# A change to a kernel

A Trainium2 kernel in Tile for eight cores. Each change is traced through the code before it is run; then its result is given, and at the end why.

## The inputs

From the reference program:

~~~python
D_MODEL = 1024
BATCH = 1
SEQ = 256
DEPTH = 2
N_HEADS = 16
HEAD_DIM = D_MODEL // N_HEADS
MOBA_BLOCK = 256
MOBA_TOPK = 3
Q_CHUNK = 32
ROPE_THETA = 10000.0
RWKV_HEAD = 64
RWKV_HEADS = D_MODEL // RWKV_HEAD
DECAY_LORA = 64
AAA_LORA = 64
GATE_LORA = 128
LNX_EPS = 64e-5
D_FF = ((8 * D_MODEL // 3 + 127) // 128) * 128
CONV_WIDTH = 3
N_MIXERS = 2
N_ATTN_LAYERS = (DEPTH + N_MIXERS - 1) // N_MIXERS
N_RWKV_LAYERS = DEPTH // N_MIXERS
RMS_EPS = 1e-6
kernel_name = 'moba_rwkv7_convffn_hybrid'
_first_inputs = setup_float32
_narrow_inputs = setup_float32
~~~

The reference program's inputs, by name, type and shape, before any split over the cores:

~~~text
x: bfloat16 [1, 256, 1024]
norm_mix: bfloat16 [2, 1024]
norm_ffn: bfloat16 [2, 1024]
norm_final: bfloat16 [1024]
attn_w_qkv: bfloat16 [1, 1024, 3072]
attn_w_o: bfloat16 [1, 1024, 1024]
rwkv_mu: bfloat16 [1, 6, 1024]
rwkv_w_rkv: bfloat16 [1, 3, 1024, 1024]
rwkv_w0: bfloat16 [1, 1024]
rwkv_w1: bfloat16 [1, 1024, 64]
rwkv_w2: bfloat16 [1, 64, 1024]
rwkv_a0: bfloat16 [1, 1024]
rwkv_a1: bfloat16 [1, 1024, 64]
rwkv_a2: bfloat16 [1, 64, 1024]
rwkv_g1: bfloat16 [1, 1024, 128]
rwkv_g2: bfloat16 [1, 128, 1024]
rwkv_k_k: bfloat16 [1, 1024]
rwkv_k_a: bfloat16 [1, 1024]
rwkv_r_k: bfloat16 [1, 16, 64]
rwkv_lnx_w: bfloat16 [1, 1024]
rwkv_lnx_b: bfloat16 [1, 1024]
rwkv_w_o: bfloat16 [1, 1024, 1024]
ffn_w_gate: bfloat16 [2, 1024, 2816]
ffn_w_up: bfloat16 [2, 1024, 2816]
ffn_conv_w: bfloat16 [2, 3, 2816]
ffn_conv_b: bfloat16 [2, 2816]
ffn_w_down: bfloat16 [2, 2816, 1024]
~~~

## The kernel

This version passes the check below.

~~~python
import contextlib
import itertools
import math
import ml_dtypes
import numpy as np
import concourse.bass as bass
from concourse import mybir
BF = mybir.dt.bfloat16
F32 = mybir.dt.float32
HF = mybir.dt.float16
I32 = mybir.dt.int32
ALU = mybir.AluOpType
ACTF = mybir.ActivationFunctionType
AX = mybir.AxisListType
CORES = ("core_a", "core_b", "hbm")
S, D, FL = 256, 1024, 352
KT = 8
MT = ((0, 128), (128, 128), (256, 96))
HS = 64.0
XS = 16.0
KAPPA = math.exp(-0.5)
def input_shard_spec():
    return {
        "attn_w_o": (None, None, CORES),
        "rwkv_w_rkv": (None, None, None, CORES),
        "rwkv_w0": (None, CORES),
        "rwkv_w2": (None, None, CORES),
        "rwkv_a0": (None, CORES),
        "rwkv_a2": (None, None, CORES),
        "rwkv_g2": (None, None, CORES),
        "rwkv_k_k": (None, CORES),
        "rwkv_k_a": (None, CORES),
        "rwkv_r_k": (None, CORES, None),
        "rwkv_lnx_w": (None, CORES),
        "rwkv_lnx_b": (None, CORES),
        "rwkv_w_o": (None, None, CORES),
        "ffn_w_gate": (None, None, CORES),
        "ffn_w_up": (None, None, CORES),
        "ffn_conv_w": (None, None, CORES),
        "ffn_conv_b": (None, CORES),
        "ffn_w_down": (None, None, CORES),
    }
def _constants():
    p = np.arange(128)
    d = p % 64
    inv = 1.0 / (10000.0 ** (np.arange(0, 64, 2, dtype=np.float32) / 64.0))
    ang = inv[d % 32][:, None] * np.arange(S, dtype=np.float32)[None, :]
    cos, sin = np.cos(ang), np.sin(ang)
    sign = np.where(d < 32, -1.0, 1.0)[:, None]
    rope = np.stack([cos, sign * sin], axis=1).astype(np.float16)
    eye = np.eye(128, dtype=np.float32)
    i, j = p[:, None], p[None, :]
    causal = np.where(j > i, np.float32(-1e30), np.float32(0.0))
    same64 = (i // 64) == (j // 64)
    j64, i64 = p[:, None] % 64, np.arange(64)[None, :]
    same16 = (j64 // 16) == (i64 // 16)
    e64 = (j64 == i64).astype(np.float32)
    cols = [
        eye,
        causal,
        same64.astype(np.float32),
        np.concatenate([(j64 < i64) & same16, (i64 < j64) & same16], axis=1).astype(np.float32),
        np.concatenate([(i64 < j64) & ~same16, e64 - 1.0 / 64], axis=1).astype(np.float32),
        np.concatenate([j64 < i64, j64 <= i64], axis=1).astype(np.float32),
        np.concatenate([e64, e64], axis=1),
    ]
    names = ["same64", "ul16", "locen", "mk", "eye64r"]
    return np.concatenate(cols, axis=1).astype(ml_dtypes.bfloat16), names, rope
def kernel(tc, ins, outs):
    nc = tc.nc
    out = outs[0]
    V, A, G, T = nc.vector, nc.scalar, nc.gpsimd, nc.tensor
    cb_np, cnames, rope_np = _constants()
    with tc.sbuf_pool(name="w", bufs=1) as W, tc.psum_pool(name="ps", bufs=8) as PS:
        _body(tc, nc, ins, out, W, PS, V, A, G, T, cb_np, cnames, rope_np)
def _body(tc, nc, ins, out, W, PS, V, A, G, T, cb_np, cnames, rope_np):
    stack = contextlib.ExitStack()
    pools = [W]
    def phase(name):
        stack.close()
        pools[0] = stack.enter_context(tc.sbuf_pool(name=name, bufs=1, reuse_waits="tile"))
    def sb(name, shape, dt=BF, tag=None):
        return pools[0].tile(list(shape), dt, name=name, tag=tag or name)
    def wsb(name, shape, dt=BF, tag=None):
        return W.tile(list(shape), dt, name=name, tag=tag or name)
    def ps(name, dt=F32):
        return PS.tile([128, 512 if dt == F32 else 1024], dt, name=name, tag="ps")
    def mm(o, l, r, start=True, stop=True):
        return T.matmul(o, l, r, start=start, stop=stop)
    def act(o, i, f=ACTF.Copy, **k):
        return A.activation(o, i, f, **k)
    groups = [list(range(8))]
    pid = nc.sync.partition_id()
    pid128 = pid * 128
    phase("attn")
    x_sb = sb("x_sb", [128, 2, D])
    nc.scalar.dma_start(out=x_sb[:, 0, :], in_=ins["x"][0, 0:128, :])
    nc.scalar.dma_start(out=x_sb[:, 1, :], in_=ins["x"][0, 128:256, :])
    cb_d = nc.inline_tensor(cb_np, name="cbf")
    rope_d = nc.inline_tensor(rope_np, name="ropef")
    eyeh = wsb("eyeh", [128, 128], HF)
    eyeb = wsb("eyeb", [128, 128])
    eyef = wsb("eyef_t", [128, 128], F32)
    nc.sync.dma_start(out=eyeb[:], in_=cb_d[:, 0:128])
    nmr = wsb("nmr", [8, 128])
    nc.sync.dma_start(out=nmr[:], in_=ins["norm_mix"][0:1, :].rearrange("l (j p) -> (l j) p", p=128))
    cbt = wsb("cbt", [128, len(cnames), 128])
    C = {n: cbt[:, k, :] for k, n in enumerate(cnames)}
    eye = eyeb[:]
    C2 = {n: C[n] for n in ("mk", "eye64r")}
    C2["mk"] = C2["mk"].rearrange("p (a t) -> p a t", a=2)
    C["u16"], C["l16"] = C["ul16"][:, 0:64], C["ul16"][:, 64:128]
    C["lo16"], C["cen"] = C["locen"][:, 0:64], C["locen"][:, 64:128]
    C["uin"], C["eye64"] = C["mk"][:, 64:128], C["eye64r"][:, 0:64]
    zc = wsb("zc", [128, 2, 128])
    wqkv = sb("wqkv", [128, 3, KT, 128])
    rope = sb("rope", [128, 2, S], HF)
    def load_qkv(n):
        nc.sync.dma_start(
            out=wqkv[:, n, :, :],
            in_=ins["attn_w_qkv"][0, :, bass.ds(pid128 + n * D, 128)].rearrange("(j p) c -> p j c", p=128))
    load_qkv(0)
    load_qkv(1)
    nc.sync.dma_start(out=rope[:], in_=rope_d[:, :, :])
    load_qkv(2)
    nc.sync.dma_start(out=zc[:, 1, :], in_=cb_d[:, 128:256])
    xs = sb("xs", [128, 2, 128])
    wo = [wsb("wo0", [128, KT, 128]), wsb("wo1", [128, KT, 128])]
    wg = [wsb(f"wg{l}", [128, KT, FL]) for l in range(2)]
    wu = [wsb(f"wu{l}", [128, KT, FL]) for l in range(2)]
    wd = [wsb(f"wd{l}", [128, 8, 3, 128]) for l in range(2)]
    wall = wsb("wall", [128, KT, 640])
    l2 = wsb("l2", [128, 128])
    g2 = wsb("g2", [128, 128])
    gfin = wsb("gfin", [128, 128])
    def ld(out, in_, after=None):
        i = nc.sync.dma_start(out=out, in_=in_)
        if after is not None:
            tc.add_manual_dep(i.ins, after.ins.name,
                              mybir.DependencyInfo(mybir.DependencyClass.Sync, mybir.DependencyReason.DATA),
                              reason="pace the loads")
    def load_cb(after=None):
        ld(cbt[:], cb_d[:, 256:].rearrange("p (n c) -> p n c", c=128), after)
    def load_gu(l, after=None):
        ld(wg[l][:], ins["ffn_w_gate"][l, :, :].rearrange("(j p) c -> p j c", p=128), after)
        ld(wu[l][:], ins["ffn_w_up"][l, :, :].rearrange("(j p) c -> p j c", p=128), after)
    def load_down(l, after=None, ms=(0, 1, 2)):
        dv = ins["ffn_w_down"][l, :, :].rearrange("(r f) c -> f r c", r=8)
        for m in ms:
            o, w = MT[m]
            ld(wd[l][0:w, :, m, :], dv[o:o + w, :, :], after)
    def load_rkv(ns, after=None):
        for n in ns:
            c = (256, 128, 384)[n]
            ld(wall[:, :, c:c + 128], ins["rwkv_w_rkv"][0, n, :, :].rearrange("(j p) c -> p j c", p=128), after)
    def load_lora(after=None):
        for nme, c, n in (("rwkv_w1", 0, 64), ("rwkv_a1", 64, 64)):
            ld(wall[:, :, c:c + n], ins[nme][0, :, :].rearrange("(j p) c -> p j c", p=128), after)
    def load_g1(after=None):
        ld(wall[:, :, 512:640], ins["rwkv_g1"][0, :, :].rearrange("(j p) c -> p j c", p=128), after)
    def load_wo1(after=None):
        ld(wo[1][:], ins["rwkv_w_o"][0, :, :].rearrange("(j p) c -> p j c", p=128), after)
        ld(gfin[:], ins["norm_final"][bass.ds(pid128, 128)].partition_broadcast(128), after)
    vec = wsb("vec", [96, 128])
    vec2 = wsb("vec2", [8, FL])
    gv = wsb("gv", [4, 128])
    V.memset(vec[:], 0.0)
    V.memset(gv[:], 0.0)
    NR = {}
    row = 0
    def vrow(name, ap, n):
        nonlocal row
        nc.gpsimd.dma_start(out=vec[row:row + n, :], in_=ap)
        NR[name] = row
        row += n
    vrow("mu", ins["rwkv_mu"][0, :, :].rearrange("l (j p) -> (l j) p", p=128), 48)
    for nme in ("rwkv_w0", "rwkv_a0", "rwkv_k_k", "rwkv_k_a", "rwkv_lnx_w", "rwkv_lnx_b"):
        vrow(nme, ins[nme][:, :], 1)
    vrow("rwkv_r_k", ins["rwkv_r_k"][:, :, :].rearrange("a h n -> a (h n)"), 1)
    nc.gpsimd.dma_start(out=vec2[0:6, :], in_=ins["ffn_conv_w"][:, :, :].rearrange("l c p -> (l c) p"))
    nc.gpsimd.dma_start(out=vec2[6:8, :], in_=ins["ffn_conv_b"][:, :])
    load_gu(0)
    ld(xs[:], ins["x"][0, :, bass.ds(pid128, 128)].rearrange("(i p) c -> p i c", p=128))
    ld(wo[0][:], ins["attn_w_o"][0, :, :].rearrange("(j p) c -> p j c", p=128))
    ld(gv[0:1, :], ins["norm_ffn"][0:1, bass.ds(pid128, 128)])
    ld(gv[1:2, :], ins["norm_mix"][1:2, bass.ds(pid128, 128)])
    ld(gv[2:3, :], ins["norm_ffn"][1:2, bass.ds(pid128, 128)])
    def load_mix(after):
        load_down(0, after)
        load_lora(after)
        load_rkv((1,), after)
        load_cb(after)
        ld(l2[0:64, :], ins["rwkv_w2"][0, :, :], after)
        ld(l2[64:128, :], ins["rwkv_a2"][0, :, :], after)
        ld(g2[:], ins["rwkv_g2"][0, :, :], after)
    e_attn = wsb("e_attn", [128, 2, 8, 128], HF)
    e_h = [wsb(f"e_h{k}", [128, 2, 8, 128], HF) for k in range(3)]
    e_ss = [wsb(f"e_ss{k}", [8, S]) for k in range(3)]
    e_act = [[wsb(f"e_act{l}_{m}", [128, 8, S], HF) for m in range(3)] for l in range(2)]
    e_z = wsb("e_z", [128, 2, 8, 128], HF)
    e_fin = wsb("e_fin", [128, 2, 8, 65], F32)
    shared = [e_attn, e_fin, e_z] + e_h + e_ss + e_act[0] + e_act[1]
    with tc.collective(replica_groups=groups, shared_outs=[t[:] for t in shared], sems=21) as cc:
        sems = list(cc.sems)
        stack2 = contextlib.ExitStack()
        stack2.enter_context(tc.manual_schedule(
            engines={mybir.EngineType.PE, mybir.EngineType.Activation, mybir.EngineType.DVE, mybir.EngineType.Pool}))
        def send(dst, src, pat):
            s = sems.pop(0)
            inc = cc.remote_dma_broadcast_einops(dst, src, remote_sem=s, repeat=pat)
            cc.wait_inc(s, inc, acquire=[dst])
        def ag(dst, src):
            send(dst, src, "R p f -> S p R f")
        cst = wsb("cst", [128, 4], F32)
        V.memset(cst[:, 2:3], math.log(XS))
        V.memset(cst[:, 0:1], 1e-6)
        V.memset(cst[:, 1:2], 64e-5)
        V.memset(cst[:, 3:4], math.log(HS))
        def rsqrt(o, i, eps, scale=1.0, post=None):
            act(o, i, ACTF.Ln, scale=scale, bias=cst[:, eps:eps + 1])
            if post is None:
                act(o, o, ACTF.Exp, scale=-0.5)
            else:
                act(o, o, ACTF.Exp, scale=-0.5, bias=post)
        A.preload_act_table_set("natural_log_exp_and_others")
        wcount = itertools.count()
        zt = wsb("zt", [128, S], HF)
        V.memset(zt[:], 0.0)
        def warm(n, w=S):
            p = ps(f"warm{next(wcount)}")
            return [mm(p[:, 0:w], zt[:, 0:128], zt[:, 0:w]) for _ in range(n)]
        warm(10)
        V.memset(zc[:, 0, :], 0.0)
        ones = wsb("ones", [8, 128])
        V.memset(ones[:], 1.0)
        onesd = wsb("onesd", [128, 1])
        V.memset(onesd[:], 1.0 / D)
        nmt = ps("nmt", BF)
        T.transpose(nmt[:, 0:8], nmr[:], eyeb[0:8, 0:8])
        nm0 = wsb("nm0", [128, 8], F32)
        V.tensor_scalar(out=nm0[:], in0=nmt[:, 0:8], scalar1=1.0 / XS, scalar2=None, op0=ALU.mult)
        V.tensor_copy(eyef[:], eyeb[:])
        V.tensor_copy(eyeh[:], eyeb[:])
        gsel = wsb("gsel", [128, 3], F32)
        vc = wsb("vc", [128, 96], F32)
        vc2 = wsb("vc2", [128, 24], F32)
        def columns():
            vt = ps("vt", BF)
            T.transpose(vt[:, 0:96], vec[:], eye[0:96, 0:96])
            V.tensor_copy(vc[:], vt[:, 0:96])
            vt2 = ps("vt2", BF)
            for m, (o, w) in enumerate(MT):
                T.transpose(vt2[0:w, 8 * m:8 * m + 8], vec2[:, o:o + w], eye[0:8, 0:8])
            V.tensor_copy(vc2[:, 0:16], vt2[:, 0:16])
            V.tensor_copy(vc2[0:96, 16:24], vt2[0:96, 16:24])
            pgv = ps("pgv", BF)
            T.transpose(pgv[:, 0:4], gv[:], eye[0:4, 0:4])
            V.tensor_scalar(out=gsel[:], in0=pgv[:, 0:3], scalar1=1.0 / HS, scalar2=None, op0=ALU.mult)
        def col(name, k=0, n=1, p=128):
            return vc[0:p, NR[name] + k:NR[name] + k + n]
        ss = sb("ss", [128, 2], F32)
        rs = sb("rs", [128, 2], F32)
        junk = sb("junk", [128, D])
        xT = sb("xT", [128, KT, S], HF)
        onesf = wsb("onesf", [128, S], F32)
        V.memset(onesf[:], 1.0)
        wrot = sb("wrot", [128, 2, KT, 128])
        x3 = [ps(f"xt{i}", BF)[:, :].rearrange("p (k t) -> p k t", t=128) for i in range(2)]
        def turn(i):
            for k in range(KT):
                T.transpose(x3[i][:, k, :], x_sb[:, i, k * 128:(k + 1) * 128], eyeb[:])
        def xin(i, k, n):
            V.tensor_tensor(out=xT[:, k:k + n, i * 128:(i + 1) * 128], in0=x3[i][:, k:k + n, :],
                            in1=nm0[:, k:k + n].unsqueeze(2).to_broadcast([128, n, 128]), op=ALU.mult)
        def rotate(n):
            V.tensor_copy(wrot[:, n, :, :].rearrange("p k (h x f) -> p (k h) x f", h=2, x=2),
                          wqkv[:, n, :, :].rearrange("p k (h x f) -> p (k h) x f", h=2, x=2)[:, :, ::-1, :])
        turn(0)
        warm(3)
        turn(1)
        xin(0, 0, 4)
        xin(0, 4, 4)
        for i in range(2):
            act(junk[:], x_sb[:, i, :], ACTF.Square, accum_out=ss[:, i:i + 1])
        rotate(0)
        xin(1, 0, 5)
        rsqrt(rs[:], ss[:], 0, scale=1.0 / D, post=cst[:, 2:3])
        for k in (5, 6, 7):
            act(xT[:, k, 128:256], x3[1][:, k, :], ACTF.Copy, scale=nm0[:, k:k + 1])
        rsb = sb("rsb", [128, 2, 128], F32)
        G.tensor_copy(rsb[:], rs[:].unsqueeze(2).to_broadcast([128, 2, 128]))
        prb = ps("prb")
        rpr = sb("rpr", [128, 2, S], F32)
        pq = [ps("pq0"), ps("pq1")]
        prt = [ps("prt0"), ps("prt1")]
        rt1 = sb("rt1", [128, 2, S], F32)
        rt2 = sb("rt2", [128, 2, S], F32)
        qr = sb("qr", [128, 2, S], HF)
        def qmm(p, w, i):
            for k in range(KT):
                mm(p[:, 128 * i:128 * i + 128], w[:, k, :], xT[:, k, 128 * i:128 * i + 128],
                   i == 0 and k == 0, i == 1 and k == KT - 1)
        def roped(n):
            sc_ = 0.125 if n == 0 else 1.0
            V.scalar_tensor_tensor(out=rt1[:, n, :], in0=pq[n][:, 0:S], scalar=sc_, in1=rpr[:, 0, :], op0=ALU.mult, op1=ALU.mult)
            V.scalar_tensor_tensor(out=rt2[:, n, :], in0=prt[n][:, 0:S], scalar=sc_, in1=rpr[:, 1, :], op0=ALU.mult, op1=ALU.mult)
            V.tensor_tensor(out=qr[:, n, :], in0=rt1[:, n, :], in1=rt2[:, n, :], op=ALU.add)
        warm(5)
        qmm(pq[0], wqkv[:, 0], 0)
        qmm(prt[0], wrot[:, 0], 0)
        qmm(pq[0], wqkv[:, 0], 1)
        qmm(prt[0], wrot[:, 0], 1)
        for i in range(2):
            mm(prb[:, i * 128:(i + 1) * 128], rsb[:, i, :], eyef[:])
        rotate(1)
        for j in range(2):
            V.tensor_tensor(out=rpr[:, j, :], in0=prb[:, 0:S], in1=rope[:, j, :], op=ALU.mult)
        roped(0)
        for w, p in ((wqkv, pq), (wrot, prt)):
            for k in range(KT):
                mm(p[1][:, 0:S], w[:, 1, k, :], xT[:, k, :], k == 0, k == KT - 1)
        roped(1)
        vv = sb("vv", [128, 2, 128], HF)
        for i in range(2):
            pv = ps(f"pv{i}")
            for k in range(KT):
                mm(pv[:, 0:128], xT[:, k, i * 128:(i + 1) * 128], wqkv[:, 2, k, :], k == 0, k == KT - 1)
            act(vv[:, i, :], pv[:, 0:128], ACTF.Copy, scale=rs[:, i:i + 1])
        nmx = sb("nmx", [128, 4], F32)
        sm = sb("sm", [128, 4], F32)
        rsm = sb("rsm", [128, 4], F32)
        pr, sc, dgn = {}, {}, {}
        order = [(0, 0), (0, 1), (1, 0), (1, 1)]
        for i, h in order:
            w, n = 128 * (i + 1), 2 * i + h
            sc[n] = ps(f"sc{n}")
            mm(sc[n][:, 0:w], eye, zc[:, 1 - i:2, :].rearrange("p a b -> p (a b)"), True, False)
        for i, h in order:
            w, n = 128 * (i + 1), 2 * i + h
            hp = slice(64 * h, 64 * h + 64)
            mm(sc[n][:, 0:w], qr[hp, 0, i * 128:(i + 1) * 128], qr[hp, 1, 0:w], False, True)
        def rowmax(n):
            w = 128 * (n // 2 + 1)
            V.tensor_reduce(out=nmx[:, n:n + 1], in_=sc[n][:, 0:w], axis=AX.X, op=ALU.max, negate=True)
            pr[n] = sb(f"pr{n}", [128, w], HF)
            act(pr[n][:], sc[n][:, 0:w], ACTF.Exp, bias=nmx[:, n:n + 1], accum_out=sm[:, n:n + 1])
        def diag(n, eng=V):
            V.reciprocal(rsm[:, n:n + 1], sm[:, n:n + 1])
            dgn[n] = sb(f"dgn{n}", [128, 128], HF)
            eng.tensor_scalar(out=dgn[n][:], in0=eyeh[:], scalar1=rsm[:, n:n + 1], scalar2=1.0, op0=ALU.mult, op1=ALU.mult)
        pt = [ps("pt0"), ps("pt1")]
        pT = [sb("pT0", [128, 2, 128], HF), sb("pT1", [128, 2, 2, 128], HF)]
        po = [ps("po0"), ps("po1")]
        aT = sb("aT", [128, 2, 128], HF)
        rowmax(0)
        rowmax(1)
        rowmax(2)
        diag(0)
        diag(1)
        rowmax(3)
        warm(7)
        for h in range(2):
            mm(pt[0][:, 128 * h:128 * h + 128], pr[h][:], dgn[h][:])
        act(pT[0][:], pt[0][:, 0:S].rearrange("p (h t) -> p h t", h=2))
        diag(2)
        warm(3)
        for h in range(2):
            hp = slice(64 * h, 64 * h + 64)
            mm(po[0][hp, 0:128], vv[:, 0, hp], pT[0][:, h, :])
        V.tensor_copy(aT[:, 0, :], po[0][:, 0:128])
        ag(e_attn[:, 0], aT[:, 0, :])
        diag(3)
        for h in range(2):
            for a in range(2):
                mm(pt[1][:, 256 * h + 128 * a:256 * h + 128 * a + 128], pr[2 + h][:, 128 * a:128 * a + 128], dgn[2 + h][:])
        for h, e in ((0, A), (1, V)):
            src = pt[1][:, 256 * h:256 * h + 256].rearrange("p (a t) -> p a t", a=2)
            if e is A:
                act(pT[1][:, h], src)
            else:
                V.tensor_copy(pT[1][:, h], src)
        warm(3)
        for h in range(2):
            hp = slice(64 * h, 64 * h + 64)
            mm(po[1][hp, 0:128], vv[:, 0, hp], pT[1][:, h, 0, :], True, False)
            mm(po[1][hp, 0:128], vv[:, 1, hp], pT[1][:, h, 1, :], False, True)
        V.tensor_copy(aT[:, 1, :], po[1][:, 0:128])
        ag(e_attn[:, 1], aT[:, 1, :])
        columns()
        hf = [wsb(f"hf{k}", [128, S], F32) for k in range(3)]
        def emit_h(k, ph, gcol, halves=None):
            hb = wsb(f"hb{k}", [128, 2, 128], HF, tag="hb")
            sq = wsb(f"sq{k}", [128, 2, 128], tag="sq")
            pss = None
            for i in range(2):
                if halves is not None:
                    halves(i)
                act(hb[:, i, :], ph[i][:, 0:128], ACTF.Copy, scale=gcol)
                ag(e_h[k][:, i], hb[:, i, :])
                act(sq[:, i, :], ph[i][:, 0:128], ACTF.Square)
                V.tensor_copy(hf[k][:, 128 * i:128 * i + 128], ph[i][:, 0:128])
            pss = ps(f"pss{k}")
            j = mm(pss[0:1, 0:S], onesd[:], sq[:].rearrange("p i t -> p (i t)"))
            ssb = wsb(f"ssb{k}", [1, S], tag="ssb")
            V.tensor_copy(ssb[:], pss[0:1, 0:S])
            send(e_ss[k][:], ssb[:], "R p f -> S (R p) f")
            return warm(9)[4]
        def rstd(k):
            prs = ps(f"prs{k}")
            mm(prs[:, 0:S], ones[:], e_ss[k][:])
            r = wsb(f"rstd{k}", [128, S], F32)
            rsqrt(r[:], prs[:, 0:S], 0, post=cst[:, 3:4])
            return r
        dgs = {}
        def conv_taps(l):
            dgs[l] = wsb(f"dgs{l}", [128, 3, 3, 128])
            for m, (o, w) in enumerate(MT):
                for c in range(3):
                    V.tensor_scalar(out=dgs[l][0:w, m, c, 0:w], in0=eye[0:w, 0:w],
                                    scalar1=vc2[0:w, 8 * m + 3 * l + c:8 * m + 3 * l + c + 1], scalar2=None, op0=ALU.mult)
        def ffn(l, resid, down):
            eh, hk = e_h[2 * l], 2 * l
            pg, pu, sl, gs = {}, {}, {}, {}
            r = None
            def part(p, wt, m, i):
                o, w = MT[m]
                for k in range(KT):
                    mm(p[0:w, 128 * i:128 * i + 128], wt[:, k, o:o + w], eh[:, i, k, :],
                       i == 0 and k == 0, i == 1 and k == KT - 1)
            def whole(p, wt, m):
                o, w = MT[m]
                for k in range(KT):
                    mm(p[0:w, 0:S].rearrange("p (i t) -> p i t", i=2), wt[:, k, o:o + w], eh[:, :, k, :], k == 0, k == KT - 1)
            def gate_out(m):
                o, w = MT[m]
                gs[m] = wsb(f"gs{l}{m}", [128, S + 2], HF, tag=f"gs{m}")
                V.memset(gs[m][:, 0:2], 0.0)
                V.tensor_tensor(out=gs[m][0:w, 2:S + 2], in0=pg[m][0:w, 0:S], in1=r[0:w, :], op=ALU.mult)
            def conv(m):
                o, w = MT[m]
                pc = ps(f"pc{l}{m}")
                for c in range(3):
                    mm(pc[0:w, 0:S], dgs[l][0:w, m, c, 0:w], gs[m][0:w, c:c + S], c == 0, c == 2)
                s0 = wsb(f"s0{l}{m}", [128, S], HF if m == 0 else F32, tag=f"s0{m}")
                act(s0[0:w, :], pc[0:w, 0:S], ACTF.Silu, bias=vc2[0:w, 8 * m + 6 + l:8 * m + 7 + l])
                if m == 0:
                    sl[m] = s0
                else:
                    sl[m] = wsb(f"sl{l}{m}", [128, S], F32, tag=f"sl{m}")
                    V.tensor_tensor(out=sl[m][0:w, :], in0=s0[0:w, :], in1=r[0:w, :], op=ALU.mult)
            def fin(m, src):
                o, w = MT[m]
                ab = wsb(f"ab{l}{m}", [128, S], HF, tag=f"ab{m}")
                V.tensor_tensor(out=ab[0:w, :], in0=src[0:w, 0:S], in1=sl[m][0:w, :], op=ALU.mult)
                ag(e_act[l][m][0:w, :, :], ab[0:w, :])
            pg[0], pu[0], pg[1] = ps(f"pg{l}0"), ps(f"pu{l}0"), ps(f"pg{l}1")
            part(pg[0], wg[l], 0, 0)
            part(pu[0], wu[l], 0, 0)
            part(pg[1], wg[l], 1, 0)
            part(pg[0], wg[l], 0, 1)
            r = rstd(hk)
            A.preload_act_table_set("silu_and_others")
            part(pu[0], wu[l], 0, 1)
            gate_out(0)
            part(pg[1], wg[l], 1, 1)
            pur = wsb(f"pur{l}", [128, S], HF, tag="pur")
            V.tensor_tensor(out=pur[:], in0=pu[0][:, 0:S], in1=r[:], op=ALU.mult)
            conv(0)
            gate_out(1)
            pg[2] = ps(f"pg{l}2")
            whole(pg[2], wg[l], 2)
            fin(0, pur)
            gate_out(2)
            conv(1)
            pu[1] = ps(f"pu{l}1")
            whole(pu[1], wu[l], 1)
            fin(1, pu[1])
            conv(2)
            pu[2] = ps(f"pu{l}2")
            whole(pu[2], wu[l], 2)
            A.preload_act_table_set("natural_log_exp_and_others")
            fin(2, pu[2])
            resid()
            for m in range(2):
                for c in range(8):
                    for i in range(2):
                        down(m, c, MT[m][1], i)
        wA = wall
        wB = wsb("wB", [128, KT, 640])
        BLK = {"k": (128, 128, 2), "w": (0, 64, 1), "a": (64, 64, 4), "r": (256, 128, 0), "g": (512, 128, 5), "v": (384, 128, 3)}
        def prep_mul(eng, b, k):
            c, n, mu = BLK[b]
            o, i, sc_ = wB[:, k, c:c + n], wall[:, k, c:c + n], col("mu", 8 * mu + k)
            if eng is A:
                act(o, i, ACTF.Copy, scale=sc_)
            elif eng is G:
                G.tensor_scalar(out=o, in0=i, scalar1=sc_, scalar2=1.0, op0=ALU.mult, op1=ALU.mult)
            else:
                V.tensor_scalar(out=o, in0=i, scalar1=sc_, scalar2=None, op0=ALU.mult)
        def prep_sub(b):
            c, n, mu = BLK[b]
            V.tensor_tensor(out=wA[:, :, c:c + n], in0=wall[:, :, c:c + n], in1=wB[:, :, c:c + n], op=ALU.subtract)
        def prep_block(b):
            for k in range(KT):
                prep_mul(V, b, k)
            prep_sub(b)
        hv = wsb("hv", [128, 4], F32)
        V.tensor_scalar(out=hv[:, 0:1], in0=col("rwkv_w0"), scalar1=0.5, scalar2=None, op0=ALU.mult)
        V.tensor_scalar(out=hv[:, 1:2], in0=col("rwkv_a0"), scalar1=0.5, scalar2=None, op0=ALU.mult)
        V.tensor_scalar(out=hv[:, 2:3], in0=col("rwkv_k_a"), scalar1=0.5, scalar2=None, op0=ALU.mult)
        V.tensor_scalar(out=hv[:, 3:4], in0=col("rwkv_k_a"), scalar1=-0.5, scalar2=1.0, op0=ALU.mult, op1=ALU.add)
        lnb2 = wsb("lnb2", [128, S], F32)
        G.tensor_copy(lnb2[:], col("rwkv_lnx_b").to_broadcast([128, S]))
        conv_taps(0)
        ph = [ps("ph00"), ps("ph01")]
        for i in range(2):
            mm(ph[i][:, 0:128], xs[:, i, :], eye, True, False)
        warm(8)
        def wo_part(l, ph, e):
            def run(i):
                for r in range(8):
                    mm(ph[i][:, 0:128], wo[l][:, r, :], e[:, i, r, :], False, r == 7)
            return run
        load_mix(emit_h(0, ph, gsel[:, 0:1], wo_part(0, ph, e_attn)))
        conv_taps(1)
        prep_block("w")
        ph1 = [ps("ph10"), ps("ph11")]
        def resid0():
            for i in range(2):
                mm(ph1[i][:, 0:128], eyef[:], hf[0][:, 128 * i:128 * i + 128], True, False)
        def down0(m, c, w, i):
            return mm(ph1[i][:, 0:128], wd[0][0:w, c, m, :], e_act[0][m][0:w, c, 128 * i:128 * i + 128],
                      False, m == 2 and c == 7)
        def last0(i):
            for c in range(8):
                down0(2, c, MT[2][1], i)
        ffn(0, resid0, down0)
        prep_block("a")
        prep_block("k")
        j = emit_h(1, ph1, gsel[:, 1:2], last0)
        load_rkv((0, 2), j)
        load_g1(j)
        load_wo1(j)
        load_gu(1, j)
        load_down(1, j)
        phase("rwkv")
        HP = (slice(0, 64), slice(64, 128))
        NC4 = range(4)
        def ch(ap):
            return ap.rearrange("p (c t) -> p c t", c=4)
        def bc4(m):
            return m.unsqueeze(1).to_broadcast([128, 4, 64])
        cs = sb("cs", [128, S + 1], F32)
        V.memset(cs[:, 0:1], 0.0)
        xn = sb("xn", [128, KT, S + 1], HF)
        V.memset(xn[:, :, 0:1], 0.0)
        r1 = rstd(1)
        warm(9)
        A.preload_act_table_set("exp_and_others")
        for k in range(KT):
            eng = G if k % 3 == 2 else V
            eng.tensor_tensor(out=xn[:, k, 1:S + 1].rearrange("p (i t) -> p i t", i=2), in0=e_h[1][:, :, k, :],
                              in1=r1[:].rearrange("p (i t) -> p i t", i=2), op=ALU.mult)
        def pmm(p, c, k):
            mm(p, wA[:, k, c:c + 128], xn[:, k, 1:S + 1], k == 0, False)
            return mm(p, wB[:, k, c:c + 128], xn[:, k, 0:S], False, k == KT - 1)
        def proj(name, c, between=None, at=4):
            p = ps(name)[:, 0:S]
            for k in range(KT):
                if k == at and between is not None:
                    between()
                i = pmm(p, c, k)
            return p, i
        for k in range(KT):
            prep_mul(V if k % 2 else A, "r", k)
        prep_sub("r")
        pk, _ = proj("pk", 128)
        ksq = sb("ksq", [128, S])
        act(ksq[:], pk, ACTF.Square, scale=col("rwkv_k_k"))
        kk = sb("kk", [128, S], F32)
        V.tensor_scalar(out=kk[:], in0=pk, scalar1=col("rwkv_k_k"), scalar2=None, op0=ALU.mult)
        pn = ps("pn")
        def norms():
            for i in range(2):
                mm(pn[:, 2 * i:2 * i + 2], ksq[:, 128 * i:128 * i + 128], C["same64"][:, 0:128:64])
        pl, _ = proj("pl", 0, norms, 3)
        nw = sb("nw", [128, 4, 4], F32)
        xh2, yy, tt_ = nw[:, 0, :], nw[:, 1, :], nw[:, 2, :]
        V.tensor_scalar(out=nw[:, 3, :], in0=pn[:, 0:4], scalar1=1e-24, scalar2=None, op0=ALU.max)
        V.tensor_scalar(out=tt_.bitcast(I32), in0=nw[:, 3, :].bitcast(I32), scalar1=0, scalar2=1,
                        op0=ALU.bitwise_not, op1=ALU.arith_shift_right)
        V.tensor_scalar(out=yy.bitcast(I32), in0=tt_.bitcast(I32), scalar1=float(0x5F3759DF), scalar2=None, op0=ALU.add)
        V.tensor_scalar(out=xh2, in0=nw[:, 3, :], scalar1=-0.5, scalar2=None, op0=ALU.mult)
        lo = sb("lo", [128, S], HF)
        for k in range(KT):
            if k == 6:
                act(lo[0:64, :], pl[0:64, :], ACTF.Tanh)
            prep_mul(A, "v", k)
        for it in range(2):
            V.tensor_tensor(out=tt_, in0=yy, in1=yy, op=ALU.mult)
            V.tensor_tensor(out=tt_, in0=tt_, in1=xh2, op=ALU.mult)
            V.scalar_tensor_tensor(out=yy, in0=tt_, scalar=1.5, in1=yy, op0=ALU.add, op1=ALU.mult)
        rnb = sb("rnb", [128, 4, 64], F32)
        G.tensor_copy(rnb[:], yy.unsqueeze(2).to_broadcast([128, 4, 64]))
        V.tensor_copy(lo[64:128, :], pl[64:128, :])
        prep_sub("v")
        pwa = ps("pwa")
        pal = ps("pal")
        def loras():
            mm(pwa[:, 0:S], l2[0:64, :], lo[0:64, :])
            mm(pal[:, 0:S], l2[64:128, :], lo[64:128, :])
        prn = ps("prn")
        def rnorm():
            for i in range(2):
                mm(prn[:, 128 * i:128 * i + 128], rnb[:, 2 * i:2 * i + 2, :].rearrange("p h k -> p (h k)"), eyef[:])
        pr_, _ = proj("pr", 256, loras, 5)
        rnorm()
        def gprep(ks):
            for k in ks:
                prep_mul(A, "g", k)
        th = sb("th", [128, 2, S], F32)
        act(th[:, 0, :], pwa[:, 0:S], ACTF.Tanh, scale=0.5, bias=hv[:, 0:1])
        act(th[:, 1, :], pal[:, 0:S], ACTF.Tanh, scale=0.5, bias=hv[:, 1:2])
        gprep((0, 1, 2))
        V.tensor_tensor_scan(out=cs[:, 1:S + 1], data0=onesf[:], data1=th[:, 0, :], initial=0.0, op0=ALU.add, op1=ALU.add)
        csm = sb("csm", [128, 4, 65], F32)
        mid = cs[:, 32:S:64].unsqueeze(2)
        V.tensor_tensor(out=csm[:, :, 0:64], in0=ch(cs[:, 0:S]), in1=mid.to_broadcast([128, 4, 64]), op=ALU.subtract)
        V.tensor_tensor(out=csm[:, :, 64:65], in0=cs[:, 64:S + 1:64].unsqueeze(2), in1=mid, op=ALU.subtract)
        dc = sb("dc", [128, 3], F32)
        V.tensor_tensor(out=dc[:], in0=cs[:, 96:S:64], in1=cs[:, 32:192:64], op=ALU.subtract)
        ee = sb("ee", [128, 4, 65], F32)
        ei = sb("ei", [128, 4, 64], F32)
        act(ei[:], csm[:, :, 1:65], ACTF.Exp, scale=0.5 * KAPPA)
        act(ee[:], csm[:], ACTF.Exp, scale=-0.5 * KAPPA)
        fst = sb("fst", [128, 3], F32)
        act(fst[:], dc[:], ACTF.Exp, scale=-0.5 * KAPPA)
        gprep((3, 4, 5))
        pv, _ = proj("pv_", 384)
        V.tensor_tensor(out=kk[:], in0=prn[:, 0:S], in1=kk[:], op=ALU.mult)
        bb = sb("bb", [128, S], F32)
        V.scalar_tensor_tensor(out=bb[:], in0=th[:, 1, :], scalar=1.0, in1=kk[:], op0=ALU.add, op1=ALU.mult)
        bt = sb("bt", [128, 4, 64])
        V.scalar_tensor_tensor(out=bt[:], in0=ch(bb[:]), scalar=0.5, in1=ei[:], op0=ALU.mult, op1=ALU.mult)
        AR = sb("AR", [128, 4, 2, 64])
        V.scalar_tensor_tensor(out=AR[:, :, 0, :], in0=ch(kk[:]), scalar=-1.0, in1=ee[:, :, 0:64], op0=ALU.mult, op1=ALU.mult)
        kf = sb("kf", [128, S], F32)
        G.tensor_scalar(out=kf[:], in0=th[:, 1, :], scalar1=hv[:, 2:3], scalar2=hv[:, 3:4], op0=ALU.mult, op1=ALU.add)
        k2 = sb("k2", [128, S], F32)
        V.tensor_tensor(out=k2[:], in0=pk, in1=kf[:], op=ALU.mult)
        kt = sb("kt", [128, 4, 64])
        G.tensor_tensor(out=kt[:], in0=ch(k2[:]), in1=ei[:], op=ALU.mult)
        vT = sb("vT", [128, S], HF)
        act(vT[:], pv)
        gprep((6, 7))
        def bmm(o, L, R, start=True, stop=True, cs_=NC4):
            for c in cs_:
                for h in HP:
                    mm(o(h, c), L[h, c, :], R[h, c, :], start is True or (start == 0 and c == cs_[0]),
                       stop is True or (stop == 0 and c == cs_[-1]))
        def bank(name):
            p = ps(name)
            return p, (lambda h, c: p[h, 64 * c:64 * c + 64])
        def pk4(name, dt=HF):
            return sb(name, [128, 4, 64], dt)
        def wide(p):
            return p[:, :].rearrange("p (c a t) -> p c a t", c=4, a=2)
        def flat(a):
            return a.rearrange("p c t -> p (c t)")
        def step(name, dst, L, R, eng, add=None):
            p, f = bank(name)
            if add is not None:
                mm(p[:, 0:S], eye, flat(add[:]), True, False)
            bmm(f, L, R, True if add is None else None, True if add is None else 0)
            if eng == "A":
                act(flat(dst[:]), p[:, 0:S])
            else:
                V.tensor_copy(flat(dst[:]), p[:, 0:S])
        gA, fA = bank("gA")
        bmm(fA, AR[:, :, 0, :], bt)
        gAT, fAT = bank("gAT")
        bmm(fAT, bt, AR[:, :, 0, :])
        AT, A0, AO, RB, E1 = pk4("AT"), pk4("A0"), pk4("AO"), pk4("RB"), pk4("E1")
        MK = sb("MK", [128, 4, 2, 64], HF)
        A2, A2t, A4, A4t, A8 = pk4("A2"), pk4("A2t"), pk4("A4"), pk4("A4t"), pk4("A8")
        E2, E4, DD, NN, NT, N2T = pk4("E2"), pk4("E4"), pk4("DD"), pk4("NN"), pk4("NT"), pk4("N2T")
        Z0, Z1, Z2, Z3 = pk4("Z0"), pk4("Z1"), pk4("Z2"), pk4("Z3")
        W1, W2, W3 = pk4("W1", BF), pk4("W2", BF), pk4("W3", BF)
        V.tensor_tensor(out=A0[:], in0=ch(gA[:, 0:S]), in1=bc4(C["l16"][:, 0:64]), op=ALU.mult)
        V.tensor_tensor(out=AT[:], in0=ch(gAT[:, 0:S]), in1=bc4(C["u16"][:, 0:64]), op=ALU.mult)
        V.tensor_tensor(out=AR[:, :, 1, :], in0=ch(pr_), in1=ee[:, :, 1:65], op=ALU.mult)
        G.tensor_tensor(out=E1[:], in0=AT[:], in1=bc4(C["eye64"][:, 0:64]), op=ALU.add)
        pvt, fvt = bank("pvt")
        for c in NC4:
            for h in HP:
                mm(fvt(h, c), vT[h, 64 * c:64 * c + 64], C["cen"][h, 0:64])
        Vc = pk4("Vc")
        act(Vc[:], ch(pvt[:, 0:S]))
        step("pA2", A2, AT, A0, "V")
        step("pA2t", A2t, A0, AT, "A")
        prep_sub("g")
        ptr = ps("ptr", BF)
        for n, src in enumerate((AR[:, :, 0, :], bt, kt)):
            for c in range(4 if n == 0 else 3):
                for h in HP:
                    q = (0, 4, 7)[n] + c
                    T.transpose(ptr[h, 64 * q:64 * q + 64], src[h, c, :], eye[h, h])
        step("pA4", A4, A2t, A2, "V")
        step("pA4t", A4t, A2, A2t, "A")
        pgl = ps("pgl")[:, 0:S]
        pmm(pgl, 512, 0)
        step("pE2", E2, A2, E1, "V", add=E1)
        V.tensor_tensor(out=AO[:], in0=ch(gA[:, 0:S]), in1=bc4(C["lo16"][:, 0:64]), op=ALU.mult)
        bp = sb("bp", [128, S], HF)
        V.scalar_tensor_tensor(out=bp[:], in0=pr_, scalar=col("rwkv_r_k"), in1=k2[:], op0=ALU.mult, op1=ALU.mult)
        gK, _ = bank("gK")
        for c in NC4:
            for h in HP:
                mm(gK[h, 128 * c:128 * c + 128], kt[h, c, :], AR[h, c, :, :].rearrange("p a t -> p (a t)"))
        step("pA8", A8, A4t, A4, "A")
        pmm(pgl, 512, 1)
        step("pE4", E4, A4, E2, "V", add=E2)
        tok = sb("tok", [128, 10, 64])
        act(tok[:].rearrange("p a b -> p (a b)"), ptr[:, 0:640])
        V.tensor_tensor(out=MK[:], in0=wide(gK), in1=C2["mk"].unsqueeze(1).to_broadcast([128, 4, 2, 64]), op=ALU.mult)
        gR, fR = bank("gR")
        bmm(fR, bt, AR[:, :, 1, :])
        Bk, Kk = tok[:, 4:7, :], tok[:, 7:10, :]
        for k in range(2, 4):
            pmm(pgl, 512, k)
        step("pDD", DD, A8, E4, "V", add=E4)
        V.tensor_tensor(out=RB[:], in0=ch(gR[:, 0:S]), in1=bc4(C["uin"][:, 0:64]), op=ALU.mult)
        step("pZ0", Z0, MK[:, :, 0, :], Vc, "A")
        for k in range(4, 6):
            pmm(pgl, 512, k)
        step("pNT", NT, AO, DD, "V")
        step("pNN", NN, DD, AO, "A")
        step("pW1", W1, DD, tok[:, 0:4, :], "A")
        step("pZ1", Z1, DD, Z0, "V")
        for k in range(6, KT):
            pmm(pgl, 512, k)
        pbo = ps("pbo")
        mm(pbo[:, 0:S], C["same64"], bp[:])
        step("pN2T", N2T, NN, NT, "V")
        step("pW2", W2, NT, W1, "A", add=W1)
        step("pZ2", Z2, NT, Z1, "V", add=Z1)
        bon = sb("bon", [128, S], F32)
        V.tensor_tensor(out=bon[:], in0=pbo[:, 0:S], in1=vT[:], op=ALU.mult)
        gl = sb("gl", [128, S], F32)
        glb = sb("glb", [128, S], HF)
        act(gl[:], pgl, ACTF.Tanh, scale=0.5)
        G.tensor_tensor(out=bon[:], in0=bon[:], in1=lnb2[:], op=ALU.add)
        G.tensor_scalar(out=glb[:], in0=gl[:], scalar1=0.5, scalar2=0.5, op0=ALU.mult, op1=ALU.add)
        warm(2)
        step("pW3", W3, N2T, W2, "A", add=W2)
        pS = [ps(f"pS{c}") for c in range(3)]
        for c in range(3):
            for h in HP:
                mm(pS[c][h, 0:64], Kk[h, c, :], Vc[h, c, :], True, False)
        step("pZ3", Z3, N2T, Z2, "V", add=Z2)
        pgt = ps("pgt")
        mm(pgt[:, 0:S], g2[:], glb[:])
        gt = sb("gt", [128, S], F32)
        bg = sb("bg", [128, S], F32)
        pph = ps("pph")
        mm(pph[:, 0:128], eye, C2["eye64r"], True, False)
        for c in (1, 2):
            for h in HP:
                mm(pph[h, 64 * c - 64:64 * c], W3[h, c, :], Bk[h, c, :], False, c == 2)
        Ph = sb("Ph", [128, 2, 64])
        act(flat(Ph[:]), pph[:, 0:128])
        S1 = [pk4(f"S{c}", BF)[:, 0, :] for c in range(1, 4)]
        for c in range(3):
            for h in HP:
                mm(pS[c][h, 0:64], Bk[h, c, :], Z3[h, c, :], False, c == 0)
            if c == 0:
                V.tensor_scalar(out=S1[0], in0=pS[0][:, 0:64], scalar1=fst[:, 0:1], scalar2=None, op0=ALU.mult)
        pQ, fQ = bank("pQ")
        mm(ch(pQ[:, 0:S]), eye, AR[:, :, 1, :], True, False)
        bmm(fQ, W3, RB, None, 0, cs_=(1, 2, 3))
        Q = pk4("Q", BF)
        act(Q[:, 1:4, :], ch(pQ[:, 0:S])[:, 1:4, :])
        act(gt[:], pgt[:, 0:S])
        G.tensor_tensor(out=bg[:], in0=bon[:], in1=gt[:], op=ALU.mult)
        A.preload_act_table_set("natural_log_exp_and_others")
        z = sb("z", [128, 2, 128], HF)
        pya = [ps("py0"), ps("py1")]
        def fy(h, c):
            return pya[c // 2][h, 64 * (c % 2):64 * (c % 2) + 64]
        for i in range(2):
            cc2 = (2 * i, 2 * i + 1)
            bmm(fy, Vc, MK[:, :, 1, :], 0, None, cs_=cc2)
            bmm(fy, Z3, RB, None, None, cs_=cc2)
        def state(c):
            for h in HP:
                mm(pS[c][h, 0:64], Ph[h, c - 1, :], S1[c - 1][h, :], False, True)
            V.tensor_scalar(out=S1[c], in0=pS[c][:, 0:64], scalar1=fst[:, c:c + 1], scalar2=None, op0=ALU.mult)
        def readout(c):
            for h in HP:
                mm(fy(h, c), S1[c - 1][h, :], Q[h, c, :], False, c % 2 == 1)
        ysq, rv, yw = sb("ysq", [128, 2, 128]), sb("rv", [128, 2, 128], F32), sb("yw", [128, 2, 128], F32)
        pva = [ps("pva0"), ps("pva1")]
        def norm_sq(i):
            act(ysq[:, i, :], pya[i][:, 0:128], ACTF.Square)
            warm(3)
            mm(pva[i][:, 0:128], C["same64"], ysq[:, i, :])
        def norm_in(i):
            V.scalar_tensor_tensor(out=yw[:, i, :], in0=pya[i][:, 0:128], scalar=col("rwkv_lnx_w"),
                                   in1=gt[:, 128 * i:128 * i + 128], op0=ALU.mult, op1=ALU.mult)
        def norm_out(i):
            rsqrt(rv[:, i, :], pva[i][:, 0:128], 1, scale=1.0 / 64)
            V.tensor_tensor(out=yw[:, i, :], in0=yw[:, i, :], in1=rv[:, i, :], op=ALU.mult)
            V.tensor_tensor(out=z[:, i, :], in0=yw[:, i, :], in1=bg[:, 128 * i:128 * i + 128], op=ALU.add)
            ag(e_z[:, i], z[:, i, :])
        state(1)
        readout(1)
        norm_sq(0)
        state(2)
        readout(2)
        readout(3)
        norm_in(0)
        norm_out(0)
        norm_sq(1)
        norm_in(1)
        warm(6)
        norm_out(1)
        ph2 = [ps("ph20"), ps("ph21")]
        for i in range(2):
            mm(ph2[i][:, 0:128], eyef[:], hf[1][:, 128 * i:128 * i + 128], True, False)
        warm(4)
        emit_h(2, ph2, gsel[:, 2:3], wo_part(1, ph2, e_z))
        pf = [ps("pf0"), ps("pf1")]
        def resid1():
            for i in range(2):
                mm(pf[i][:, 0:128], hf[2][:, i * 128:(i + 1) * 128], eyef[:], True, False)
        def down1(m, c, w, i):
            mm(pf[i][:, 0:128], e_act[1][m][0:w, c, i * 128:(i + 1) * 128], wd[1][0:w, c, m, :], False, m == 2 and c == 7)
        ffn(1, resid1, down1)
        fb = wsb("fb", [128, 2, 65], F32)
        fj = wsb("fj", [128, 128])
        for i in range(2):
            for c in range(8):
                down1(2, c, MT[2][1], i)
            V.tensor_tensor(out=fb[:, i, 0:64].bitcast(BF), in0=pf[i][:, 0:128], in1=gfin[:], op=ALU.mult)
            act(fj[:], pf[i][:, 0:128], ACTF.Square, accum_out=fb[:, i, 64:65])
            send(e_fin[:, i], fb[:, i, :], "R p f -> S p R f")
        fss = wsb("fss", [128, 2], F32)
        ob = wsb("ob", [128, 2, D])
        for i in range(2):
            V.tensor_reduce(out=fss[:, i:i + 1], in_=e_fin[:, i, :, 64:65], axis=AX.XY, op=ALU.add)
            rsqrt(fss[:, i:i + 1], fss[:, i:i + 1], 0, scale=1.0 / D)
            V.tensor_scalar(out=ob[:, i, :].rearrange("p (r f) -> p r f", r=8), in0=e_fin[:, i, :, 0:64].bitcast(BF),
                            scalar1=fss[:, i:i + 1], scalar2=None, op0=ALU.mult)
            nc.sync.dma_start(out=out[0, i * 128:(i + 1) * 128, :], in_=ob[:, i, :])
        stack2.close()
        stack.close()
~~~

## The check

Each version is built for the chip and then run in the instruction-level simulator with its race detector on. The run must end, and the outputs must be finite and agree with the reference within bounds. A version can fail by a data race, a semaphore race, a deadlock, NaN or inf, wrong values, a read of memory that it has not written, or a refusal by the build. The simulator fills memory that was never written with NaN and refuses most reads of bytes that still belong to an earlier tile. Tile gives a tile its slot at its first write; tiles of one tag take their slots in the order in which the code first writes them, while other ready work may be reordered; a deadlock over slots is found when the kernel is built.

## Change 1, to the kernel above

~~~diff
--- before.py
+++ after.py
@@ -186,8 +186,8 @@
     ld(gv[1:2, :], ins["norm_mix"][1:2, bass.ds(pid128, 128)])
     ld(gv[2:3, :], ins["norm_ffn"][1:2, bass.ds(pid128, 128)])
     def load_mix(after):
+        load_lora(after)
         load_down(0, after)
-        load_lora(after)
         load_rkv((1,), after)
         load_cb(after)
         ld(l2[0:64, :], ins["rwkv_w2"][0, :, :], after)
@@ -265,10 +265,10 @@
         onesf = wsb("onesf", [128, S], F32)
         V.memset(onesf[:], 1.0)
         wrot = sb("wrot", [128, 2, KT, 128])
-        x3 = [ps(f"xt{i}", BF)[:, :].rearrange("p (k t) -> p k t", t=128) for i in range(2)]
+        x3 = [ps(f"xt{i}", BF)[:, :].rearrange("p (k t) -> p k t", t=128) for i in range(3)]
         def turn(i):
             for k in range(KT):
-                T.transpose(x3[i][:, k, :], x_sb[:, i, k * 128:(k + 1) * 128], eyeb[:])
+                T.transpose(x3[2 if i == 1 and k > 4 else i][:, k, :], x_sb[:, i, k * 128:(k + 1) * 128], eyeb[:])
         def xin(i, k, n):
             V.tensor_tensor(out=xT[:, k:k + n, i * 128:(i + 1) * 128], in0=x3[i][:, k:k + n, :],
                             in1=nm0[:, k:k + n].unsqueeze(2).to_broadcast([128, n, 128]), op=ALU.mult)
@@ -286,15 +286,15 @@
         xin(1, 0, 5)
         rsqrt(rs[:], ss[:], 0, scale=1.0 / D, post=cst[:, 2:3])
         for k in (5, 6, 7):
-            act(xT[:, k, 128:256], x3[1][:, k, :], ACTF.Copy, scale=nm0[:, k:k + 1])
+            act(xT[:, k, 128:256], x3[2][:, k, :], ACTF.Copy, scale=nm0[:, k:k + 1])
         rsb = sb("rsb", [128, 2, 128], F32)
         G.tensor_copy(rsb[:], rs[:].unsqueeze(2).to_broadcast([128, 2, 128]))
         prb = ps("prb")
         rpr = sb("rpr", [128, 2, S], F32)
         pq = [ps("pq0"), ps("pq1")]
         prt = [ps("prt0"), ps("prt1")]
-        rt1 = sb("rt1", [128, 2, S], F32)
-        rt2 = sb("rt2", [128, 2, S], F32)
+        rt1 = sb("rt1", [128, 2, S], HF)
+        rt2 = sb("rt2", [128, 2, S], HF)
         qr = sb("qr", [128, 2, S], HF)
         def qmm(p, w, i):
             for k in range(KT):
@@ -309,9 +309,9 @@
         qmm(pq[0], wqkv[:, 0], 0)
         qmm(prt[0], wrot[:, 0], 0)
         qmm(pq[0], wqkv[:, 0], 1)
-        qmm(prt[0], wrot[:, 0], 1)
         for i in range(2):
             mm(prb[:, i * 128:(i + 1) * 128], rsb[:, i, :], eyef[:])
+        qmm(prt[0], wrot[:, 0], 1)
         rotate(1)
         for j in range(2):
             V.tensor_tensor(out=rpr[:, j, :], in0=prb[:, 0:S], in1=rope[:, j, :], op=ALU.mult)
@@ -348,7 +348,7 @@
             V.reciprocal(rsm[:, n:n + 1], sm[:, n:n + 1])
             dgn[n] = sb(f"dgn{n}", [128, 128], HF)
             eng.tensor_scalar(out=dgn[n][:], in0=eyeh[:], scalar1=rsm[:, n:n + 1], scalar2=1.0, op0=ALU.mult, op1=ALU.mult)
-        pt = [ps("pt0"), ps("pt1")]
+        pt = [ps("pt0"), ps("pt10"), ps("pt11")]
         pT = [sb("pT0", [128, 2, 128], HF), sb("pT1", [128, 2, 2, 128], HF)]
         po = [ps("po0"), ps("po1")]
         aT = sb("aT", [128, 2, 128], HF)
@@ -358,28 +358,28 @@
         diag(0)
         diag(1)
         rowmax(3)
-        warm(7)
+        warm(8)
         for h in range(2):
             mm(pt[0][:, 128 * h:128 * h + 128], pr[h][:], dgn[h][:])
-        act(pT[0][:], pt[0][:, 0:S].rearrange("p (h t) -> p h t", h=2))
+        V.tensor_copy(pT[0][:], pt[0][:, 0:S].rearrange("p (h t) -> p h t", h=2))
         diag(2)
         warm(3)
         for h in range(2):
             hp = slice(64 * h, 64 * h + 64)
             mm(po[0][hp, 0:128], vv[:, 0, hp], pT[0][:, h, :])
-        V.tensor_copy(aT[:, 0, :], po[0][:, 0:128])
+        act(aT[:, 0, :], po[0][:, 0:128])
         ag(e_attn[:, 0], aT[:, 0, :])
         diag(3)
         for h in range(2):
             for a in range(2):
-                mm(pt[1][:, 256 * h + 128 * a:256 * h + 128 * a + 128], pr[2 + h][:, 128 * a:128 * a + 128], dgn[2 + h][:])
-        for h, e in ((0, A), (1, V)):
-            src = pt[1][:, 256 * h:256 * h + 256].rearrange("p (a t) -> p a t", a=2)
-            if e is A:
+                mm(pt[1 + h][:, 128 * a:128 * a + 128], pr[2 + h][:, 128 * a:128 * a + 128], dgn[2 + h][:])
+            src = pt[1 + h][:, 0:256].rearrange("p (a t) -> p a t", a=2)
+            if h == 0:
                 act(pT[1][:, h], src)
+                warm(1)
             else:
                 V.tensor_copy(pT[1][:, h], src)
-        warm(3)
+                warm(2)
         for h in range(2):
             hp = slice(64 * h, 64 * h + 64)
             mm(po[1][hp, 0:128], vv[:, 0, hp], pT[1][:, h, 0, :], True, False)
@@ -391,7 +391,6 @@
         def emit_h(k, ph, gcol, halves=None):
             hb = wsb(f"hb{k}", [128, 2, 128], HF, tag="hb")
             sq = wsb(f"sq{k}", [128, 2, 128], tag="sq")
-            pss = None
             for i in range(2):
                 if halves is not None:
                     halves(i)
@@ -399,12 +398,12 @@
                 ag(e_h[k][:, i], hb[:, i, :])
                 act(sq[:, i, :], ph[i][:, 0:128], ACTF.Square)
                 V.tensor_copy(hf[k][:, 128 * i:128 * i + 128], ph[i][:, 0:128])
+            warm(4)
             pss = ps(f"pss{k}")
-            j = mm(pss[0:1, 0:S], onesd[:], sq[:].rearrange("p i t -> p (i t)"))
+            mm(pss[0:1, 0:S], onesd[:], sq[:].rearrange("p i t -> p (i t)"))
             ssb = wsb(f"ssb{k}", [1, S], tag="ssb")
             V.tensor_copy(ssb[:], pss[0:1, 0:S])
             send(e_ss[k][:], ssb[:], "R p f -> S (R p) f")
-            return warm(9)[4]
         def rstd(k):
             prs = ps(f"prs{k}")
             mm(prs[:, 0:S], ones[:], e_ss[k][:])
@@ -418,15 +417,16 @@
                 for c in range(3):
                     V.tensor_scalar(out=dgs[l][0:w, m, c, 0:w], in0=eye[0:w, 0:w],
                                     scalar1=vc2[0:w, 8 * m + 3 * l + c:8 * m + 3 * l + c + 1], scalar2=None, op0=ALU.mult)
-        def ffn(l, resid, down):
+        def ffn(l, resid, down, hook=None):
             eh, hk = e_h[2 * l], 2 * l
             pg, pu, sl, gs = {}, {}, {}, {}
             r = None
             def part(p, wt, m, i):
                 o, w = MT[m]
                 for k in range(KT):
-                    mm(p[0:w, 128 * i:128 * i + 128], wt[:, k, o:o + w], eh[:, i, k, :],
-                       i == 0 and k == 0, i == 1 and k == KT - 1)
+                    j = mm(p[0:w, 128 * i:128 * i + 128], wt[:, k, o:o + w], eh[:, i, k, :],
+                           i == 0 and k == 0, i == 1 and k == KT - 1)
+                return j
             def whole(p, wt, m):
                 o, w = MT[m]
                 for k in range(KT):
@@ -454,7 +454,9 @@
                 V.tensor_tensor(out=ab[0:w, :], in0=src[0:w, 0:S], in1=sl[m][0:w, :], op=ALU.mult)
                 ag(e_act[l][m][0:w, :, :], ab[0:w, :])
             pg[0], pu[0], pg[1] = ps(f"pg{l}0"), ps(f"pu{l}0"), ps(f"pg{l}1")
-            part(pg[0], wg[l], 0, 0)
+            j = part(pg[0], wg[l], 0, 0)
+            if hook is not None:
+                hook(j)
             part(pu[0], wu[l], 0, 0)
             part(pg[1], wg[l], 1, 0)
             part(pg[0], wg[l], 0, 1)
@@ -497,9 +499,9 @@
                 G.tensor_scalar(out=o, in0=i, scalar1=sc_, scalar2=1.0, op0=ALU.mult, op1=ALU.mult)
             else:
                 V.tensor_scalar(out=o, in0=i, scalar1=sc_, scalar2=None, op0=ALU.mult)
-        def prep_sub(b):
+        def prep_sub(b, eng=V):
             c, n, mu = BLK[b]
-            V.tensor_tensor(out=wA[:, :, c:c + n], in0=wall[:, :, c:c + n], in1=wB[:, :, c:c + n], op=ALU.subtract)
+            eng.tensor_tensor(out=wA[:, :, c:c + n], in0=wall[:, :, c:c + n], in1=wB[:, :, c:c + n], op=ALU.subtract)
         def prep_block(b):
             for k in range(KT):
                 prep_mul(V, b, k)
@@ -521,9 +523,12 @@
                 for r in range(8):
                     mm(ph[i][:, 0:128], wo[l][:, r, :], e[:, i, r, :], False, r == 7)
             return run
-        load_mix(emit_h(0, ph, gsel[:, 0:1], wo_part(0, ph, e_attn)))
+        emit_h(0, ph, gsel[:, 0:1], wo_part(0, ph, e_attn))
         conv_taps(1)
-        prep_block("w")
+        def hook0(j):
+            load_mix(j)
+            for k in range(KT):
+                prep_mul(G, "w", k)
         ph1 = [ps("ph10"), ps("ph11")]
         def resid0():
             for i in range(2):
@@ -534,10 +539,15 @@
         def last0(i):
             for c in range(8):
                 down0(2, c, MT[2][1], i)
-        ffn(0, resid0, down0)
-        prep_block("a")
-        prep_block("k")
-        j = emit_h(1, ph1, gsel[:, 1:2], last0)
+        ffn(0, resid0, down0, hook0)
+        for k in range(KT):
+            prep_mul(V, "a", k)
+            prep_mul(A, "k", k)
+        prep_sub("w")
+        prep_sub("a")
+        prep_sub("k")
+        emit_h(1, ph1, gsel[:, 1:2], last0)
+        j = warm(9)[4]
         load_rkv((0, 2), j)
         load_g1(j)
         load_wo1(j)
~~~

### Trace

1. The hunks in the diff's order.
- `load_mix`: `load_lora` (writes `wall` columns 0:128) moves in front of `load_down(0)`.
- `x3`: a third PSUM tile `xt2`; transposes of half 1 with k = 5, 6, 7 go to it, and the three ACT copies read it.
- `rt1`, `rt2`: F32 becomes fp16, 2 KiB per partition less in all.
- The two `prb` matmuls move ahead of `qmm(prt[0], wrot[:, 0], 1)`.
- `pt`: `pt1` is split into `pt10` and `pt11`, one bank per head; `warm(7)` becomes `warm(8)`.
- The copies to `pT[0]` and `aT[:, 0]` swap engines. The loop for i = 1 interleaves matmul, copy and warm.
- `emit_h`: `warm(4)` before `pss`; the trailing `warm(9)` and the return value go.
- `ffn`: gains `hook`; `part` returns its last matmul.
- `prep_sub`: gains `eng`, default V.
- `load_mix` is paced by a matmul inside `ffn(0)`; block "w" is multiplied on Pool there; "a" on DVE and "k" on ACT follow `ffn(0)`, then three subtractions.
- `j = warm(9)[4]` follows `emit_h(1)`.

2. Does every byte read in `x3` have a writer? For i = 0 the index expression gives 0 for all k, so `xt0` gets k = 0..7. For i = 1, k = 0..4 goes to `xt1` and k = 5..7 to `xt2[:, 5:8, :]`. `xin(1, 0, 5)` reads `x3[1][:, 0:5, :]`, and the ACT copies read `x3[2][:, k, :]` for k = 5, 6, 7. Reads match writes. Columns 640 to 1023 of a 1024-element bf16 tile lie inside 2 KiB. Each transpose writes 128 contiguous 2-byte elements, an even run on a 4-byte boundary, which the Trainium skill's PSUM page gives as the form where each element lands at its own address.

3. PSUM slots at the start: can eight banks run out in a cycle? First writes run warm, `nmt`, `xt0`, warm, `xt1`, `xt2`, warm, `pq0`, `prt0`, `prb`, `pq1`, `prt1`, `pv0`, `pv1`, `sc0`.. . Taken as a ring, `prt0` reuses the first warm's slot, `prb` takes `nmt`'s, `pq1` takes `xt0`'s, `prt1` a warm's, `pv0` `xt1`'s, `pv1` `xt2`'s. `xt0` ends with `xin(0, 4, 4)`, `xt1` with `xin(1, 0, 5)`, `xt2` with the ACT copy k = 7. All three stand in the code before the matmuls that want the slots, and wait for no later PE work. Then `sc1` wants `pq0`'s slot, freed by `roped(0)`, and `sc3` wants `prb`'s, freed by the `rpr` products. Neither needs a score. No cycle exists.

4. Can `prb` ahead of the second `prt0` half block PE for ever, or damage a sum? It needs `rsb` from Pool, from `rs` on ACT, from the two Squares of `x_sb`. None of these reads a `pq` or `prt` bank. `prt0`'s open group sits in its own bank, so the `start=True` of `prb` clears bits only in `prb`'s bank. The second `prb` matmul clears bits again but not data, and nothing accumulates there. The `rpr` products follow on DVE after `rotate(1)`.

5. Is fp16 in `rt1` and `rt2` too coarse or out of range? The projection is scaled by 1/16 and `rpr` carries 16 times the reciprocal RMS, so the products are of the size of a normalised q or k, far under 65504. The sum `qr` was fp16 already, so two more roundings near 2^-11 are added. PSUM's word rule for writes of a 2-byte type does not apply to `rt1` and `rt2`, which are in SBUF. With SEQ equal to MOBA_BLOCK there is one block, so no selection can flip.

6. Attention half 0 with swapped engines. DVE order: rowmax 0, 1, 2, diag 0, 1, rowmax 3, copy of `pT[0]`, diag 2, diag 3, copy of `pT[1][:, 1]`. ACT order: four Exps, `aT[:, 0]`, copy of `pT[1][:, 0]`. PE order: `pt0`, warm, `po0`, `pt10`, warm, `pt11`, warm, `po1`. `pT[0]` needs `pt0`, which needs diag 0 and 1, earlier on DVE. `aT[:, 0]` needs `po0`, which needs the `pT[0]` copy. diag 2 and 3 need Exps that precede `aT` on ACT. Every arrow points forward, so no engine waits on its own later work. ACT and DVE both read PSUM legally and write fp16 into SBUF.

7. The loop for half 1. At h = 0, two matmuls write `pt10` columns 0:128 and 128:256 from `pr[2]`, width 256, and ACT reads 0:256. At h = 1 the same happens with `pt11`, `pr[3]` and DVE. Could ACT reading `pt10` collide with PE writing `pt11`? They are different tiles of a whole bank each, and two live tiles never share one. The `po[1]` matmuls read `pT[1][:, h, 0]` and `pT[1][:, h, 1]`, both written. The extra warm tiles have no reader and end with their own matmul.

8. `emit_h`. `pss` is still created before its matmul, and `warm(4)` writes another bank. The open groups of `ph[0]` and `ph[1]` have ended by then. Callers of the lost return value: `load_mix(emit_h(...))` is replaced, `j = emit_h(1, ...)` becomes `j = warm(9)[4]`, and the third call discarded it. `warm(9)` returns nine instructions, so index 4 exists. The send count is unchanged: 2 + 9 + 6 + 2 + 2 = 21, equal to `sems=21`.

9. The hook: does anything read a `load_mix` buffer before the load now stands in the code? Its buffers are `wd[0]`, `wall` 0:256, `cbt`, `l2`, `g2`. Between `emit_h(0)` and the hook stand `conv_taps(1)`, which reads `eyeb` and `vc2`, and the first `part`, which reads `wg[0]` and `e_h[0]`. Neither touches them. `down0` reads `wd[0]` at the end of `ffn(0)`; C entries are read in the rwkv part. Inside `hook0`, `load_mix(j)` precedes the Pool multiplies, so reads of `wall[:, k, 0:64]` follow the DMA in code order and Tile puts a wait between them.

10. Can that pacing deadlock? The DMAs wait on `j`, the k = 7 matmul of `part(pg[0], wg[0], 0, 0)`. That matmul needs `e_h[0][:, 0]` and `wg[0]`, both from earlier transfers. Pool then waits for `load_lora`. Suppose the later sends also stood behind Pool: they would be late only, since `load_lora` needs nothing sent after `e_h[0]`. The issuing engine of the sends is not printed, but neither placement makes a loop. All cores run the same order.

11. The new operands. `G.tensor_scalar` takes bf16 SBUF input, an fp32 `vc` column and the immediate 1.0; no PSUM is involved. `wB` and `hook0`'s helpers are bound before `ffn(0)` is called, and `columns()` wrote `vc` earlier. Each Q7 core reads its own partitions of `vc` and `wall`.

12. The in-place subtractions. `prep_sub("w")` overwrites `wall` 0:64 after Pool's eight reads; "a" follows DVE's own reads; "k" follows ACT's eight copies and reads `wB` 128:256 written by them. Columns are disjoint between blocks and cross-engine waits come from tracked accesses. `wall` 128:256 is loaded by `load_rkv((1,))` in the hook. ACT's wait for it, in front of `emit_h(1)`, depends only on `j`. The subtraction gives the same bf16 values as before.

13. Weighing: no fault was found. The riskiest new access is Pool's read of `wall[:, k, 0:64]` inside `ffn(0)`, closed by `load_mix(j)` standing first in `hook0`; next is the extra bank `xt2`, closed by its three ACT reads before `pv1`. The forecast is that the version passes, the remaining doubt lying in builder rules not visible here.

Verdict before the run: it passes the check (chance of passing: 90 in 100).

### Result

The version passed the check.

## Why change 1 passed

A near version read memory that it had not written, or went out of bounds:

~~~text
concourse.bass_interp.WorkerFailure: Worker process crashed during simulation: 1 (exit code 1), 3 (exit code 1), 4 (exit code 1), 5 (exit code 1), 6 (exit code 1), 8 (exit code 1)
Worker 1 raised RuntimeError: Attempt to read data for sbuf tensor wall_132 (id: 24) accessed memory that's uninitialized
(The other workers' errors are in this exception's `raised`, and on stderr.)
~~~

From that version to this one:

~~~diff
--- before.py
+++ after.py
@@ -526,6 +526,8 @@
         emit_h(0, ph, gsel[:, 0:1], wo_part(0, ph, e_attn))
         conv_taps(1)
-        for k in range(KT):
-            prep_mul(G, "w", k)
+        def hook0(j):
+            load_mix(j)
+            for k in range(KT):
+                prep_mul(G, "w", k)
         ph1 = [ps("ph10"), ps("ph11")]
         def resid0():
@@ -538,5 +540,5 @@
             for c in range(8):
                 down0(2, c, MT[2][1], i)
-        ffn(0, resid0, down0, load_mix)
+        ffn(0, resid0, down0, hook0)
         for k in range(KT):
             prep_mul(V, "a", k)
~~~

The place where this change could most easily have broken is the order between the `wall` loads and the new Pool multiplies. `load_mix` no longer runs straight after `emit_h(0, ...)`; `ffn` calls it through `hook(j)`, after `part(pg[0], wg[l], 0, 0)`. The multiplies `prep_mul(G, "w", k)` read `wall[:, k, 0:64]`, which `load_lora` fills; the only other writer is the later in-place `prep_sub("w")`.

In `hook0`, `load_mix(j)` stands before the loop, so each read follows its DMA in the code and Tile orders the two.

The near version shows what this prevents. Its loop stood at top level after `conv_taps(1)`, while `load_mix` was itself the hook and ran only inside `ffn(0, resid0, down0, load_mix)`. All eight reads were therefore recorded before any write of those bytes. The message names an uninitialized read of `wall_132` but not the instruction; in that version only these eight multiplies read `wall` ahead of its loads, so the read is one of theirs and the missing write is that of the later `load_lora`.

The rule comes from the code together with Tile's tracking of accesses in code order: a read waits for writes already recorded, not for one issued later. The unwritten bytes are the checker's finding, from the message. The kernel before the change was protected by `load_mix(emit_h(...))` standing ahead of `prep_block("w")`.

On a chip. No chip run of this version is shown, and a pass in the simulator leaves that open.

The trace in hindsight. The forecast was right. Step 9 decided it: it names the buffers of `load_mix`, finds no reader between `emit_h(0)` and the hook, and rests the Pool reads on `load_mix(j)` coming first inside `hook0`. Step 13 names that same access as the riskiest, and the near version failed on `wall`.

Recounted: 2 + 9 + 6 + 2 + 2 gives 21 sends, and a ring of eight slots puts `pv1` on the slot of `xt2`.

Step 10 left open which engine issues the sends, and argued both cases. The pass settles for the simulator that the pacing does not deadlock, that `xt2` fits and that fp16 `rt1` and `rt2` stay within the bounds.

To carry over. When a load moves into a callback that runs later, check that every reader of its buffer is also issued after that call in the code, because Tile orders a read only behind writes already recorded.
